# A change to a kernel

A Trainium2 kernel in Tile for eight cores. Each change is traced through the code before it is run; then its result is given, and at the end why.

## The inputs

From the reference program:

~~~python
D_MODEL = 1024
BATCH = 1
SEQ = 512
DEPTH = 1
CHUNK = 64
N_HEADS = 8
HEAD_DIM = 64
D_ATTN = N_HEADS * HEAD_DIM
LEFT_CHUNKS = 8
BAND = (LEFT_CHUNKS + 1) * CHUNK
REL_CLIP = 128
N_REL = 2 * REL_CLIP + 1
D_CONV = D_MODEL // 2
CONV_W = 31
N_BRANCH = 2
D_IN = 2 * D_CONV + 3 * D_ATTN + N_BRANCH * D_MODEL
PEER_HEADS = 8
PEER_NKEYS = 128
PEER_N = PEER_NKEYS * PEER_NKEYS
PEER_DQ = 256
PEER_DH = PEER_DQ // 2
PEER_TOPK = 16
PEER_BLOCK = 128
EPS = 1e-6
NEG_INF = -1e30
kernel_name = 'hybrid_conv_chunkattn_peer_adaln'
_drawn_inputs = setup_float32
def setup_float32(seed: int = 0) -> dict:
    key = jax.random.key(0)
    ks = jax.random.split(key, 24)
    f32 = jnp.float32
    def nrm(k, shape, scale):
        return jax.random.normal(k, shape, f32) * scale
    L, D = DEPTH, D_MODEL
    return {
        'x': nrm(ks[0], (BATCH, SEQ, D), 1.0),
        'c': nrm(ks[1], (BATCH, D), 1.0),
        'w_ada': nrm(ks[2], (L, D, 6 * D), 0.5 * D ** -0.5),
        'b_ada': nrm(ks[3], (L, 6 * D), 0.02),
        'norm1_g': 1.0 + nrm(ks[4], (L, D), 0.1),
        'norm2_g': 1.0 + nrm(ks[5], (L, D), 0.1),
        'w_in': nrm(ks[6], (L, D, D_IN), D ** -0.5),
        'conv_dw': nrm(ks[7], (L, CONV_W, D_CONV), CONV_W ** -0.5),
        'conv_b': nrm(ks[8], (L, D_CONV), 0.02),
        'conv_ln_g': 1.0 + nrm(ks[9], (L, D_CONV), 0.1),
        'conv_ln_b': nrm(ks[10], (L, D_CONV), 0.02),
        'w_conv_out': nrm(ks[11], (L, D_CONV, D), D_CONV ** -0.5),
        'q_norm_g': 1.0 + nrm(ks[12], (L, HEAD_DIM), 0.1),
        'k_norm_g': 1.0 + nrm(ks[13], (L, HEAD_DIM), 0.1),
        'rel_bias': nrm(ks[14], (L, N_HEADS, N_REL), 0.5),
        'w_attn_out': nrm(ks[15], (L, D_ATTN, D), D_ATTN ** -0.5),
        'w_out': nrm(ks[16], (L, D, D), D ** -0.5),
        'peer_wq': nrm(ks[17], (L, D, PEER_HEADS * PEER_DQ), D ** -0.5),
        'peer_keys': nrm(ks[18], (L, PEER_HEADS, 2, PEER_NKEYS, PEER_DH), PEER_DH ** -0.5),
        'peer_u': nrm(ks[19], (L, PEER_N, D), D ** -0.5),
        'peer_v': nrm(ks[20], (L, PEER_N, D), PEER_HEADS ** -0.5),
    }
def setup_float32(seed=0):
    import zlib
    import numpy as np
    out = dict(_drawn_inputs(seed))
    spreads = {}
    factors = {'b_ada': 4.096,
     'norm1_g': 4.14,
     'norm2_g': 2.697,
     'conv_b': 8.0,
     'conv_ln_g': 4.216,
     'conv_ln_b': 23.077,
     'q_norm_g': 8.0,
     'k_norm_g': 8.0,
     'rel_bias': 4.995}
    for name, (base, spread) in spreads.items():
        noise = np.random.default_rng([zlib.crc32(name.encode()), seed]).standard_normal(out[name].shape)
        drawn = base * np.exp(spread * noise) if base else spread * noise
        out[name] = __import__('jax').numpy.asarray(drawn.astype(out[name].dtype))
    for name, factor in factors.items():
        out[name] = (out[name] * factor).astype(out[name].dtype)
    return out
def setup_inputs():
    return {k: jnp.asarray(v).astype(jnp.bfloat16) for k, v in setup_float32(0).items()}
~~~

## The kernel

This version passes the check below. Parts that the changes do not touch are left out, as marked.

~~~python
from concourse import mybir
import concourse.bass as bass
from concourse.masks import make_identity
BF = mybir.dt.bfloat16
F32 = mybir.dt.float32
U32 = mybir.dt.uint32
ALU = mybir.AluOpType
AF = mybir.ActivationFunctionType
AX = mybir.AxisListType
EN = mybir.EngineType
GROUPS = [list(range(8))]
EPS = 1e-6
# ... lines 13 to 20 left out
def kernel(tc, ins, outs):
    nc = tc.nc
    V, S, T, P, Q = nc.vector, nc.scalar, nc.tensor, nc.gpsimd, nc.sync
    pid = nc.sync.partition_id()
    def exchange(dst, src, **kw):
        red = "reduce" in kw
        with tc.collective(replica_groups=GROUPS, shared_outs=[dst], shared_ins=[src] if red else [], sems=1) as cc:
            (r,) = cc.sems
            inc = cc.remote_dma_broadcast_einops(dst, src, remote_sem=r, **kw)
            cc.wait_inc(r, inc, acquire=[dst], acquire_for_writing=[src] if red else [])
    x, w_in = ins["x"], ins["w_in"]
    with tc.sbuf_pool(name="const", bufs=1) as cst, tc.sbuf_pool(name="big", bufs=1) as big, \
            tc.psum_pool(name="ps", bufs=8) as psp, tc.tile_pool(name="dr", bufs=1, space=bass.MemoryType.DRAM) as drp, \
            tc.manual_schedule(engines={EN.PE, EN.Activation, EN.DVE, EN.SP, EN.Pool}):
        def bank(dt=F32):
            return psp.tile([128, 512] if dt == F32 else [128, 1024], dt, tag="b", name="b")
        wa = big.tile([128, 16384], BF, tag="r1", name="xa")
        xt = wa[:, 6144:10240].rearrange("p (t n) -> p t n", t=4)
        wab = wa[:, 10240:12288].rearrange("p (b n) -> p b n", b=8)
        wqkv = wa[:, 12288:13824].rearrange("p (b n) -> p b n", b=8)
        wgt = wa[:, 13824:15872].rearrange("p (b n) -> p b n", b=8)
        wad = wa[:, 0:6144].rearrange("p (b n) -> p b n", b=8)
        ust = big.tile([128, 16, 1024], BF, tag="r2", name="ust")
        wy = big.tile([128, 16, 1024], BF, tag="wv", name="wy")
        wco, wao, wot = wy[:, 0:4, :], wy[:, 4:8, :], wy[:, 8:16, :]
        wqh = cst.tile([128, 8, 256], BF, name="wqh")
        keyT = cst.tile([128, 2, 128], BF, name="keyT")
        fr = tc.sbuf_pool(name="front", bufs=1)
        frp = fr.__enter__()
        ccol = frp.tile([128, 8], BF, name="ccol")
        S.dma_start(out=ccol[:], in_=ins["c"][0, :].rearrange("(p b) -> p b", b=8))
        brows = frp.tile([72, 128], BF, name="brows")
        rows_of = lambda n: ins[n][0, :].rearrange("(b p) -> b p", p=128)
# ... lines 54 to 70 stand in the diff
            wcol(wqkv[:, :, 64 * j:64 * j + 64], 1024 + 512 * j, 64)
        qkg = frp.tile([128, 2, 64], BF, name="qkg")
        for j, n in enumerate(("q_norm_g", "k_norm_g")):
            P.dma_start(out=qkg[:, j, :], in_=ins[n][0:1, :].to_broadcast([128, 64]))
        P.dma_start(out=brows[56:64, :], in_=rows_of("norm2_g"))
        P.dma_start(out=brows[64:68, :], in_=rows_of("conv_ln_g"))
        P.dma_start(out=brows[68:72, :], in_=rows_of("conv_ln_b"))
        cbrow = frp.tile([1, 64], BF, name="cbrow")
        xo = frp.tile([64, 1024], BF, name="xo")
        kst = frp.tile([128, 2, 128], BF, name="kst")
        def loads_a():
            for j in range(4):
                wcol(wab[:, :, 64 * j:64 * j + 64], 512 * (j // 2), 64)
# ... lines 84 to 103 stand in the diff
        V.tensor_copy(out=identf[:], in_=ident[:])
        flip = cst.tile([128, 128], BF, name="flip")
        P.memset(flip[:], 0.0)
        P.affine_select(out=flip[:], in_=flip[:], compare_op=ALU.not_equal, fill=1.0, base=-127,
                        pattern=[[1, 128]], channel_multiplier=1)
        onesf = cst.tile([128, 128], F32, name="onesf")
        V.memset(onesf[:], 1.0)
        onesb = cst.tile([128, 128], BF, name="onesb")
        V.memset(onesb[:], 1.0)
        meanb = cst.tile([128, 128], BF, name="meanb")
        V.memset(meanb[:], 1.0 / 1024)
        epst = cst.tile([128, 1], F32, name="epst")
        V.memset(epst[:], EPS)
        mhalf = cst.tile([128, 1], F32, name="mhalf")
        V.memset(mhalf[:], -0.5)
        dmy = cst.tile([128, 1], F32, name="dmy")
        iom = cst.tile([128, 128, 16], BF, name="iom")
        P.iota(iom[:], pattern=[[1, 128], [0, 16]], base=0, channel_multiplier=0, allow_small_or_imprecise_dtypes=True)
        cf = frp.tile([128, 3, 8], F32, name="cf")
        chl = frp.tile([128, 8, 2], BF, name="chl")
        S.activation(out=cf[:, 0, :], in_=ccol[:], func=AF.Tanh, scale=0.5)
        S.activation(out=dmy[:], in_=epst[:], func=AF.Sqrt)
        V.scalar_tensor_tensor(out=cf[:, 1, :], in0=cf[:, 0, :], scalar=1.0, in1=ccol[:], op0=ALU.add, op1=ALU.mult)
        V.tensor_scalar(out=cf[:, 2, :], in0=cf[:, 1, :], scalar1=0.5, scalar2=None, op0=ALU.mult)
        V.tensor_copy(out=chl[:, :, 0], in_=cf[:, 2, :])
        V.tensor_tensor(out=chl[:, :, 1], in0=cf[:, 2, :], in1=chl[:, :, 0], op=ALU.subtract)
        frow = frp.tile([1, 640], BF, name="frow")
        V.tensor_copy(out=frow[:, 0:384], in_=rb[:, 256:257].to_broadcast([1, 384]))
        for k in range(2):
            pf = bank()
            pc = bank(BF)
            T.transpose(pc[:, 0:1], rb[:, 128 - 128 * k:256 - 128 * k], ident[0:1, 0:1])
            rc = frp.tile([128, 1], BF, name="rc%d" % k)
            V.tensor_copy(out=rc[:], in_=pc[:, 0:1])
            T.matmul(pf[0:1, 0:128], lhsT=rc[:], rhs=flip[:], start=True, stop=True)
            V.tensor_copy(out=frow[:, 384 + 128 * k:512 + 128 * k], in_=pf[0:1, 0:128])
        fdr = drp.tile([1, 640], BF, name="fdr")
        Q.dma_start(out=fdr[:], in_=frow[:])
        mb = frp.tile([128, 512], BF, name="mb")
        fap = fdr[:]
        Q.dma_start(out=mb[:], in_=bass.AP(fap.tensor, fap.offset, [[1, 128], [1, 512]]))
        f1 = tc.sbuf_pool(name="f1", bufs=1)
        f1p = f1.__enter__()
        ss = frp.tile([128, 4], F32, name="ss")
        rs = frp.tile([128, 3, 4], F32, name="rs")
        rh = frp.tile([128, 4], BF, name="rh")
        junk = f1p.tile([128, 1024], BF, tag="rsb", name="junk")
        dg = f1p.tile([128, 4, 2, 128], BF, tag="dg", name="dg")
        pm = bank()
        def rms(t0, t1):
            for t in range(t0, t1):
                S.activation(out=junk[:], in_=xt[:, t, :], func=AF.Square, accum_out=ss[:, t:t + 1])
            r = slice(t0, t1)
            S.activation(out=rs[:, 0, r], in_=ss[:, r], func=AF.Sqrt, scale=1.0 / 1024, bias=epst[:])
            V.reciprocal(out=rs[:, 0, r], in_=rs[:, 0, r])
            V.tensor_copy(out=rh[:, r], in_=rs[:, 0, r])
            V.tensor_copy(out=rs[:, 1, r], in_=rh[:, r])
            V.tensor_tensor(out=rs[:, 2, r], in0=rs[:, 0, r], in1=rs[:, 1, r], op=ALU.subtract)
            for t in range(t0, t1):
                for z in range(2):
                    V.tensor_scalar(out=dg[:, t, z, :], in0=ident[:], scalar1=rs[:, 1 + z, t:t + 1], scalar2=None, op0=ALU.mult)
        def modcols(h):
            for k in range(3 * h, 3 * h + 3):
                for b in range(8):
                    T.matmul(pm[:, 2 * k:2 * k + 2], lhsT=wad[:, b, 128 * k:128 * k + 128], rhs=chl[:, b, :], start=b == 0, stop=b == 7)
        xrs = []
        def scaled(b, r):
            if b == len(xrs):
                xrs.append(bank())
            for t in r:
                for z in range(2):
                    T.matmul(xrs[b][:, 128 * t:128 * t + 128], lhsT=xt[:, t, 128 * b:128 * b + 128], rhs=dg[:, t, z, :], start=z == 0, stop=z == 1)
        pt = bank(BF)
        T.transpose(pt[:, 0:16], cw[:].rearrange("a b c -> a (b c)"), ident[0:16, 0:16])
        wtap = frp.tile([128, 16], F32, name="wtap")
        V.tensor_scalar(out=wtap[:], in0=pt[:, 0:16], scalar1=0.5, scalar2=None, op0=ALU.mult)
        id2 = frp.tile([128, 64], BF, name="id2")
        P.tensor_tensor(out=id2[:], in0=ident[:, 0:64], in1=ident[:, 64:128], op=ALU.add)
        dtap = frp.tile([128, 16, 64], BF, name="dtap")
        P.tensor_tensor(out=dtap[:], in0=id2[:].unsqueeze(1).to_broadcast([128, 16, 64]),
                        in1=wtap[:].unsqueeze(2).to_broadcast([128, 16, 64]), op=ALU.mult)
# ... lines 185 to 189 left out
        mc = frp.tile([128, 6], F32, name="mc")
        V.tensor_reduce(out=mc[:], in_=pm[:, 0:12].rearrange("p (k z) -> p k z", z=2), axis=AX.X, op=ALU.add)
        modx = cst.tile([128, 8, 6], F32, name="modx")
        exchange(modx[:], mc[:], repeat="R p f -> S p R f")
        V.tensor_copy(out=wab[0:1, 0, 0:1], in_=mc[0:1, 0:1])
        loads_a()
        rms(3, 4)
        pt = bank(BF)
        T.transpose(pt[:, 0:72], brows[:], ident[0:72, 0:72])
        bc = cst.tile([128, 72], F32, name="bc")
        V.tensor_copy(out=bc[:], in_=pt[:, 0:72])
        for b in range(4):
            scaled(b, range(3, 4))
        mod = cst.tile([128, 48], F32, name="mod")
        V.tensor_tensor(out=mod[:], in0=modx[:].rearrange("p r f -> p (r f)"), in1=bc[:, 0:48], op=ALU.add)
        a1 = cst.tile([128, 8], F32, name="a1")
        V.scalar_tensor_tensor(out=a1[:], in0=mod[:, 8:16], scalar=1.0, in1=bc[:, 48:56], op0=ALU.add, op1=ALU.mult)
        hh = f1p.tile([128, 8, 512], BF, name="hh")
        with tc.sbuf_pool(name="hp", bufs=5) as hp:
            h32s = []
            copier = [V.tensor_copy, V.tensor_copy, P.tensor_copy, S.copy, V.tensor_copy, P.tensor_copy, S.copy, V.tensor_copy]
            def wide(b):
                h32 = hp.tile([128, 512], F32, name="h32")
                S.activation(out=h32[:], in_=xrs[b][:], func=AF.Identity, scale=a1[:, b:b + 1], bias=mod[:, b:b + 1])
                h32s.append(h32)
            def low(b):
                for t in range(4):
                    T.matmul(pq[t][:, 0:128], lhsT=hls[b][:, 128 * t:128 * t + 128], rhs=wqkv[:, b, 0:128], start=False, stop=b == 7)
            hls = []
            for b in range(4):
                wide(b)
            pq = [bank() for _ in range(4)]
            copier[0](out=hh[:, 0, :], in_=h32s[0][:])
            for b in range(8):
                if b < 7:
                    copier[b + 1](out=hh[:, b + 1, :], in_=h32s[b + 1][:])
                hl = hp.tile([128, 512], BF, name="hl")
                hls.append(hl)
                V.tensor_tensor(out=hl[:], in0=h32s[b][:], in1=hh[:, b, :], op=ALU.subtract)
                for t in range(4):
                    T.matmul(pq[t][:, 0:192], lhsT=hh[:, b, 128 * t:128 * t + 128], rhs=wqkv[:, b, :], start=b == 0, stop=False)
                if b + 4 < 8:
                    scaled(b + 4, range(4))
                    wide(b + 4)
                if b > 0:
                    low(b - 1)
# ... lines 236 to 243 stand in the diff
        f2 = tc.sbuf_pool(name="f2", bufs=1, reuse_waits="tile")
        f2p = f2.__enter__()
        pab = [bank() for _ in range(2)]
# ... lines 247 to 262 stand in the diff
        tb = f1p.tile([128, 512], F32, tag="dg", name="tb")
        tb1 = f2p.tile([64, 512], F32, name="tb1")
        ta = f2p.tile([64, 512], F32, name="ta")
# ... lines 266 to 285 stand in the diff
                T.matmul(pg[:], lhsT=wgt[:, b, 128 * j:128 * j + 128], rhs=hh[:, b, :], start=b == 0, stop=b == 7)
# ... lines 287 to 301 stand in the diff
            for e in engines:
                i = next(ublk)
                pu = bank(BF)
                for b in range(8):
                    T.transpose(pu[:, 128 * b:128 * b + 128], ust[:, i, 128 * b:128 * b + 128], ident[:])
                (V.tensor_copy if e == "v" else S.copy)(out=ut[:, :, i, :], in_=pu[:].rearrange("p (b e) -> p b e", b=8))
        gr = frp.tile([128, 8, 2, 64], BF, name="gr")
        send = frp.tile([128, 2, 4, 64], BF, name="send")
        recv = frp.tile([64, 2, 8, 64], BF, name="recv")
        pr = wa[:, 0:2048].rearrange("p (t n) -> p t n", t=4)
        st = f2p.tile([128, 4, 3], F32, name="st")
        pcv = bank()
        def conv(t):
            for p in range(16):
# ... lines 316 to 357 stand in the diff
            T.transpose(pt[:, 64 * b:64 * b + 64], xo[:, 128 * b:128 * b + 128], ident[0:64, 0:64])
        S.copy(out=xoT[:], in_=pt[:, 0:512].rearrange("p (b l) -> p b l", b=8))
        V.scalar_tensor_tensor(out=a2[:], in0=mod[:, 32:40], scalar=1.0, in1=bc[:, 56:64], op0=ALU.add, op1=ALU.mult)
        V.tensor_scalar(out=ga1[:], in0=mod[:, 16:24], scalar1=0.5, scalar2=None, op0=ALU.mult)
        utr("s")
        bns = f2p.tile([64, 6], F32, name="bns")
        mv = f2p.tile([64, 4], F32, name="mv")
        rc_, ra_ = recv[:, 1].rearrange("p r c -> p (r c)"), recv[:, 0].rearrange("p r c -> p (r c)")
        V.bn_stats(out=bns[:], in_=rc_)
# ... lines 367 to 373 stand in the diff
        for j in range(4):
            T.transpose(pz[:, 64 * j:64 * j + 64], zc[:, 128 * j:128 * j + 128], ident[0:64, 0:64])
        lnb = lambda z: bc[:, 64 + 4 * z:68 + 4 * z].unsqueeze(2).to_broadcast([128, 4, 64])
        tz = f2p.tile([128, 4, 64], F32, name="tz")
        vz = f2p.tile([128, 4, 64], F32, name="vz")
# ... lines 379 to 398 stand in the diff
        m1 = f2p.tile([128, 8, 64], F32, name="m1")
        m2 = f2p.tile([128, 8, 64], F32, name="m2")
        mg = f2p.tile([128, 8, 64], BF, name="mg")
        v8 = lambda t: t[:, 0:512].rearrange("p (d l) -> p d l", d=8)
# ... lines 403 to 431 stand in the diff
        V.tensor_copy(out=keyT[:], in_=pk[:, 0:256].rearrange("p (a b) -> p a b", a=2))
# ... lines 433 to 453 stand in the diff
                ps = bank()
                for t in (2 * g, 2 * g + 1):
                    for z in range(2):
                        c = 256 * (t % 2) + 128 * z
                        T.matmul(ps[:, c:c + 128], lhsT=qT[:, z, 128 * t:128 * t + 128], rhs=keyT[:, z, :], start=True, stop=True)
                psc.append(ps)
            r2t = big.tile([128, 2, 8192], BF, tag="r2", name="r2t")
            A = r2t[:, 0].rearrange("p (i t) -> p i t", i=16)
            oh = r2t[:, 1].rearrange("p (a z n k) -> p a z n k", a=2, z=2, n=128)
            xw = big.tile([128, 2, 4, 8, 16, 16], BF, tag="r1", name="xw")
# ... lines 464 to 470 stand in the diff
            dsm = ex.tile([128, 16, 16], BF, name="dsm")
            pos, last = 0, 0
            for a0, na, nb in rows:
                for q in range(na):
                    P.memset(stm[:, a0 + q, :], float(pos + nb * q))
# ... lines 476 to 501 stand in the diff
                sv = lp.tile([128, m, 16], F32, name="sv")
                si = lp.tile([128, m, 16], U32, name="si")
                ws_ = [lp.tile([128, 128], F32, name="wk%d" % j, bufs=1) for j in range(m)]
                src = lambda j: psc[tiles[j // 2] // 2][:, 256 * (tiles[j // 2] % 2) + 128 * (j % 2):][:, 0:128]
                for j in range(m):
                    V.max(out=sv[:, j, 0:8], in_=src(j))
                for j in range(m):
                    V.match_replace(out=ws_[j][:], in_to_replace=sv[:, j, 0:8], in_values=src(j), imm_value=NEG)
                for j in range(m):
                    V.max(out=sv[:, j, 8:16], in_=ws_[j][:])
                for j in range(m):
                    V.max_index(out=si[:, j, 0:8], in_max=sv[:, j, 0:8], in_values=src(j))
                for j in range(m):
                    V.max_index(out=si[:, j, 8:16], in_max=sv[:, j, 8:16], in_values=ws_[j][:])
                sv4 = sv[:].rearrange("p (h z) a -> p h z a", z=2)
                cand = lp.tile([128, nt, 50], F32, name="cand")
                pos = 0
                for a0, na, nb in rows:
                    n = na * nb
                    V.tensor_tensor(out=cand[:, :, pos:pos + n].rearrange("p h (a b) -> p h a b", b=nb),
                                    in0=sv4[:, :, 0, a0:a0 + na].unsqueeze(3).to_broadcast([128, nt, na, nb]),
                                    in1=sv4[:, :, 1, 0:nb].unsqueeze(2).to_broadcast([128, nt, na, nb]), op=ALU.add)
                    pos += n
                sf = lp.tile([128, m, 16], BF, name="sf")
                P.tensor_copy(out=sf[:], in_=si[:])
                sf4 = sf[:].rearrange("p (h z) a -> p h z a", z=2)
                dl = lp.tile([128, nt, 16], BF, name="dl")
                P.tensor_copy(out=dl[:, :, 0:1], in_=sf4[:, :, 0, 0:1])
                P.tensor_tensor(out=dl[:, :, 1:16], in0=sf4[:, :, 0, 1:16], in1=sf4[:, :, 0, 0:15], op=ALU.subtract)
                dlm = lp.tile([128, nt, 16, 16], BF, name="dlm")
                P.tensor_copy(out=dlm[:], in_=dl[:].unsqueeze(3).to_broadcast([128, nt, 16, 16]))
                sfm = lp.tile([128, nt, 16, 16], BF, name="sfm")
                P.tensor_copy(out=sfm[:], in_=sf4[:, :, 1, :].unsqueeze(3).to_broadcast([128, nt, 16, 16]))
# ... lines 535 to 545 left out
                V.tensor_tensor(out=e[:], in0=top[:], in1=top[:, :, 0:1].to_broadcast([128, nt, 16]), op=ALU.subtract)
# ... lines 547 to 559 left out
                over = lambda t: t.unsqueeze(2).to_broadcast(g4)
                const = lambda t: t.unsqueeze(1).to_broadcast(g4)
                ak = "p h a k -> p h k a"
                V.tensor_tensor(out=ge[:], in0=over(tf[:]), in1=const(stm[:]), op=ALU.is_ge)
                V.tensor_tensor(out=pd[:], in0=ge[:], in1=const(dsm[:]), op=ALU.mult)
                with nc.allow_low_precision(reason="sums of key indices below 128 are exact"):
                    V.tensor_reduce(out=bk[:], in_=pd[:].rearrange(ak), axis=AX.X, op=ALU.add)
                    V.tensor_tensor(out=pd[:], in0=ge[:], in1=dlm[:], op=ALU.mult)
                    V.tensor_reduce(out=L[:, :, 0, :], in_=pd[:].rearrange(ak), axis=AX.X, op=ALU.add)
                    V.tensor_tensor(out=bk[:], in0=tf[:], in1=bk[:], op=ALU.subtract)
                    V.tensor_tensor(out=ge[:], in0=over(bk[:]), in1=const(iom[:, 0:16, :]), op=ALU.is_equal)
                    V.tensor_tensor(out=pd[:], in0=ge[:], in1=sfm[:], op=ALU.mult)
                    V.tensor_reduce(out=L[:, :, 1, :], in_=pd[:].rearrange(ak), axis=AX.X, op=ALU.add)
                V.tensor_reduce(out=es[:, 0, :], in_=e[:], axis=AX.X, op=ALU.add)
                V.reciprocal(out=es[:, 1, :], in_=es[:, 0, :])
                V.tensor_tensor(out=L[:, :, 2, :], in0=e[:], in1=es[:, 1, :].unsqueeze(2).to_broadcast([128, nt, 16]), op=ALU.mult)
                lr = lp.tile([16 * nt, 8, 48], BF, name="lr")
                exchange(lr[:], L[:].rearrange("p t q c -> p t (q c)"), rearrange="R (S k) t f -> S (t k) R f")
                return lr
            def lists(tiles, lr):
                n = 16 * len(tiles)
                pl = bank(BF)
                ls = lp.tile([n, 3, 8, 16], BF, name="ls")
                V.tensor_copy(out=ls[:], in_=lr[:].rearrange("p r (q c) -> p q r c", q=3))
                for q in range(3):
                    T.transpose(pl[:, n * q:n * q + n], ls[:, q].rearrange("p r c -> p (r c)"), ident[0:n, 0:n])
# ... lines 586 to 588 left out
            def onehots(t, lt, c):
                oi, oj = oh[:, t % 2, 0], oh[:, t % 2, 1]
                mid = lambda q: lt[:, q, 16 * c:16 * c + 16].unsqueeze(1).to_broadcast([128, 128, 16])
                V.tensor_tensor(out=oj, in0=iom[:], in1=mid(1), op=ALU.is_equal)
                V.tensor_tensor(out=oi, in0=iom[:], in1=mid(0), op=ALU.is_equal)
                V.tensor_tensor(out=oi, in0=oi, in1=mid(2), op=ALU.mult)
            def spread(t):
                oi, oj = oh[:, t % 2, 0], oh[:, t % 2, 1]
                for g in range(4):
                    pw = bank()
                    for q in range(4):
                        k = 4 * g + q
                        T.matmul(pw[:, 128 * q:128 * q + 128], lhsT=oj[:, :, k], rhs=oi[:, :, k], start=True, stop=True)
                    S.copy(out=xw[:, 0, t, :, :, 4 * g:4 * g + 4], in_=pw[:].rearrange("p (t c i) -> p c i t", t=4, c=8))
                f = lambda a: a.rearrange("p r i l -> p r (i l)")
                exchange(f(xw[:, 1, t]), f(xw[:, 0, t]), rearrange="R p S f -> S p R f")
            def gated(t):
                av = A[:, :, 128 * t:128 * t + 128].rearrange("p i (r k) -> p i r k", r=8)
                V.tensor_tensor(out=av, in0=av, in1=xw[:, 1, t].rearrange("p r i k -> p i r k"), op=ALU.mult)
            red = ex.tile([128, 1024], BF, name="red")
            fib = ex.tile([128, 1024], BF, name="fib")
            own = lambda a, t: a[32 * t:32 * t + 16, :]
            def down(t, n):
                acc = bank()
                for i in range(16):
                    T.matmul(acc[:], lhsT=A[:, i, 128 * t:128 * t + 128], rhs=vt[:, i, 512 * n:512 * n + 512], start=i == 0, stop=i == 15)
                return acc
            def reduced(t, accs, cols):
                part = lp.tile([128, 1024], BF, name="part", bufs=2)
                for c, acc in zip(cols, accs):
                    V.tensor_tensor(out=part[:, c:c + 512], in0=acc[:], in1=ga2[:, c:c + 512], op=ALU.mult)
                c = slice(cols[0], cols[-1] + 512)
                exchange(own(red, t)[:, c], part[:, c], reduce="R (S k) d -> S k d", op=ALU.add)
            def final(t, c0=0, c1=1024):
                c = slice(c0, c1)
                V.tensor_tensor(out=own(fib, t)[:, c], in0=own(red, t)[:, c], in1=own(x1k, t)[:, c], op=ALU.add)
                ev = every[32 * t:32 * t + 16, :, c]
                exchange(ev, own(fib, t)[:, c], repeat="R p f -> S p R f")
                Q.dma_start(out=outs[0][0, 128 * t:128 * t + 128, c].rearrange("(r k) d -> k r d", r=8), in_=ev)
# ... lines 628 to 636 stand in the diff
            onehots(0, lt, 0)
            acts(2)
            spread(0)
            onehots(1, lt, 1)
            acts(2)
            spread(1)
            gated(0)
            a00 = down(0, 0)
            onehots(2, lt, 2)
            spread(2)
            a01 = down(0, 1)
            gated(1)
            onehots(3, lt, 3)
            a10 = down(1, 0)
            reduced(0, [a00, a01], [0, 512])
            spread(3)
            a11 = down(1, 1)
            gated(2)
            final(0)
            a20 = down(2, 0)
            reduced(1, [a10, a11], [0, 512])
            a21 = down(2, 1)
            gated(3)
# ... lines 660 to 668 left out
~~~

## The check

Each version is built for the chip and then run in the instruction-level simulator with its race detector on. The run must end, and the outputs must be finite and agree with the reference within bounds. A version can fail by a data race, a semaphore race, a deadlock, NaN or inf, wrong values, a read of memory that it has not written, or a refusal by the build. The simulator fills memory that was never written with NaN and refuses most reads of bytes that still belong to an earlier tile. Tile gives a tile its slot at its first write; tiles of one tag take their slots in the order in which the code first writes them, while other ready work may be reordered; a deadlock over slots is found when the kernel is built.

## Change 1, to the kernel above

~~~diff
--- before.py
+++ after.py
@@ -54,17 +54,22 @@
         S.dma_start(out=brows[0:48, :], in_=rows_of("b_ada"))
         S.dma_start(out=brows[48:56, :], in_=rows_of("norm1_g"))
         rb = frp.tile([1, 257], BF, name="rb")
-        Q.dma_start(out=rb[:], in_=ins["rel_bias"][0, bass.ds(pid, 1), :])
         cw = frp.tile([16, 2, 64], BF, name="cw")
         P.memset(cw[:], 0.0)
-        Q.dma_start(out=cw[0:15, :, :], in_=ins["conv_dw"][0, 0:30, bass.ds(pid * 64, 64)].rearrange("(a b) c -> a b c", b=2))
-        Q.dma_start(out=cw[15:16, 0, :], in_=ins["conv_dw"][0, 30:31, bass.ds(pid * 64, 64)])
-        for t in range(3):
+        def load_x(t):
             Q.dma_start(out=xt[:, t, :], in_=x[0, 128 * t:128 * t + 128, :])
-        for h in range(2):
+        def load_ada(h):
             Q.dma_start(out=wad[:, :, 384 * h:384 * h + 384],
                         in_=ins["w_ada"][0, :, 384 * h:384 * h + 384].rearrange("(p b) n -> p b n", b=8))
-        Q.dma_start(out=xt[:, 3, :], in_=x[0, 384:512, :])
+        load_x(0)
+        Q.dma_start(out=rb[:], in_=ins["rel_bias"][0, bass.ds(pid, 1), :])
+        load_x(1)
+        Q.dma_start(out=cw[0:15, :, :], in_=ins["conv_dw"][0, 0:30, bass.ds(pid * 64, 64)].rearrange("(a b) c -> a b c", b=2))
+        load_x(2)
+        Q.dma_start(out=cw[15:16, 0, :], in_=ins["conv_dw"][0, 30:31, bass.ds(pid * 64, 64)])
+        load_ada(0)
+        load_ada(1)
+        load_x(3)
         def wcol(dst, base, n):
             Q.dma_start(out=dst, in_=w_in[0, :, bass.ds(pid * n + base, n)].rearrange("(b p) n -> p b n", p=128))
         for j in range(3):
@@ -84,20 +89,21 @@
             for j in range(2):
                 wcol(wgt[:, :, 128 * j:128 * j + 128], 2560 + 1024 * j, 128)
             Q.dma_start(out=cbrow[:], in_=ins["conv_b"][0:1, bass.ds(pid * 64, 64)])
-            for g in range(3):
-                load_u(g)
+            load_u(0)
             Q.dma_start(out=wao, in_=ins["w_attn_out"][0].rearrange("(b p) n -> p b n", p=128))
+            Q.dma_start(out=wco, in_=ins["w_conv_out"][0].rearrange("(b p) n -> p b n", p=128))
             for t in range(4):
                 Q.dma_start(out=xo[16 * t:16 * t + 16, :], in_=x[0, bass.ds(pid * 16 + 128 * t, 16), :])
             Q.dma_start(out=wot, in_=ins["w_out"][0].rearrange("(b p) n -> p b n", p=128))
-            Q.dma_start(out=wco, in_=ins["w_conv_out"][0].rearrange("(b p) n -> p b n", p=128))
+            load_u(1)
         def load_u(g):
             Q.dma_start(out=ust[:, 4 * g:4 * g + 4, :],
                         in_=ins["peer_u"][0, 512 * g:512 * g + 512, :].rearrange("(i j) d -> j i d", j=128))
         def loads_b():
-            load_u(3)
+            load_u(2)
             Q.dma_start(out=wqh[:], in_=ins["peer_wq"][0, :, bass.ds(pid * 256, 256)].rearrange("(b p) n -> p b n", p=128))
             Q.dma_start(out=kst[:], in_=ins["peer_keys"][0, bass.ds(pid, 1)].rearrange("h z k d -> k (h z) d"))
+            load_u(3)
         ident = cst.tile([128, 128], BF, name="ident")
         make_identity(nc, ident[:])
         identf = cst.tile([128, 128], F32, name="identf")
@@ -236,8 +242,15 @@
             low(7)
         qk = frp.tile([128, 4, 128], F32, name="qk")
         vv = frp.tile([128, 4, 64], BF, name="vv")
-        for t in range(4):
-            (S.copy if t % 2 else V.tensor_copy)(out=qk[:, t, :], in_=pq[t][:, 0:128])
+        ssq = frp.tile([128, 8], F32, name="ssq")
+        sq = f1p.tile([128, 8, 64], F32, tag="rsb", name="sq")
+        for t in range(2, 4):
+            V.tensor_copy(out=qk[:, t, :], in_=pq[t][:, 0:128])
+        for t in range(2):
+            for a in range(2):
+                S.activation(out=sq[:, 2 * t + a, :], in_=pq[t][:, 64 * a:64 * a + 64], func=AF.Square, accum_out=ssq[:, 2 * t + a:2 * t + a + 1])
+        for t in range(2):
+            V.tensor_copy(out=qk[:, t, :], in_=pq[t][:, 0:128])
         V.memset(mb[64:128, 448:512], -1.0e30)
         a2 = cst.tile([128, 8], F32, name="a2")
         ga1 = cst.tile([128, 8], F32, name="ga1")
@@ -247,16 +260,13 @@
         for j in (1, 0):
             for b in range(8):
                 T.matmul(pab[j][:], lhsT=wab[:, b, 128 * j:128 * j + 128], rhs=hh[:, b, :], start=b == 0, stop=b == 7)
-        sq = f1p.tile([128, 8, 64], F32, tag="rsb", name="sq")
         qk8 = qk[:].rearrange("p t (a d) -> p (t a) d", a=2)
-        V.tensor_tensor(out=sq[:], in0=qk8, in1=qk8, op=ALU.mult)
-        ssq = f2p.tile([128, 8], F32, name="ssq")
-        V.tensor_reduce(out=ssq[:], in_=sq[:], axis=AX.X, op=ALU.add)
-        rq = f2p.tile([128, 8], F32, name="rq")
-        S.activation(out=rq[:], in_=ssq[:], func=AF.Sqrt, scale=1.0 / 64, bias=epst[:])
-        gq = f2p.tile([128, 2, 64], F32, name="gq")
-        V.tensor_scalar(out=gq[:, 0, :], in0=qkg[:, 0, :], scalar1=0.125, scalar2=None, op0=ALU.mult)
-        V.tensor_copy(out=gq[:, 1, :], in_=qkg[:, 1, :])
+        V.tensor_tensor(out=sq[:, 4:8, :], in0=qk8[:, 4:8, :], in1=qk8[:, 4:8, :], op=ALU.mult)
+        V.tensor_reduce(out=ssq[:, 4:8], in_=sq[:, 4:8, :], axis=AX.X, op=ALU.add)
+        rq = f2p.tile([128, 4, 2], F32, name="rq")
+        S.activation(out=rq[:].rearrange("p t a -> p (t a)"), in_=ssq[:], func=AF.Sqrt, scale=1.0 / 64, bias=epst[:])
+        gq = f2p.tile([128, 64], F32, name="gq")
+        V.scalar_tensor_tensor(out=gq[:], in0=qkg[:, 0, :], scalar=0.125, in1=qkg[:, 1, :], op0=ALU.mult, op1=ALU.mult)
         V.reciprocal(out=rq[:], in_=rq[:])
         u2 = frp.tile([128, 544], BF, name="u2")
         P.memset(u2[:], 0.0)
@@ -266,20 +276,21 @@
         S.activation(out=tb[:], in_=pab[1][:], func=AF.Tanh, scale=0.5)
         S.activation(out=tb1[:], in_=tb[0:64, :], func=AF.Identity, bias=onesf[0:64, 0:1])
         S.copy(out=ta[:], in_=pab[0][0:64, :])
-        P.tensor_tensor(out=u2[0:64, 30:542], in0=tb1[:], in1=ta[:], op=ALU.mult)
         for t in range(4):
             S.copy(out=vv[:, t, :], in_=pq[t][:, 128:192])
-        qn = f2p.tile([128, 4, 2, 64], F32, name="qn")
-        V.tensor_tensor(out=sq[:], in0=qk8, in1=rq[:].unsqueeze(2).to_broadcast([128, 8, 64]), op=ALU.mult)
-        V.tensor_tensor(out=qn[:], in0=sq[:].rearrange("p (t a) d -> p t a d", a=2),
-                        in1=gq[:].unsqueeze(1).to_broadcast([128, 4, 2, 64]), op=ALU.mult)
-        hl6 = f2p.tile([128, 4, 3, 2, 64], BF, name="hl6")
-        V.tensor_copy(out=hl6[:, :, 0:2, 0, :], in_=qn[:])
-        V.tensor_tensor(out=hl6[:, :, 0, 1, :], in0=qn[:, :, 0, :], in1=hl6[:, :, 0, 0, :], op=ALU.subtract)
-        V.tensor_tensor(out=hl6[:, :, 2, 0, :], in0=qn[:, :, 1, :], in1=hl6[:, :, 1, 0, :], op=ALU.subtract)
-        V.tensor_copy(out=hl6[:, :, 1:3, 1, :], in_=hl6[:, :, 1:3, 0, :])
+        qn = f2p.tile([128, 2, 4, 64], F32, name="qn")
+        hl5 = f2p.tile([128, 4, 5, 64], BF, name="hl5")
+        qk4 = qk[:].rearrange("p t (a d) -> p t a d", a=2)
+        P.tensor_tensor(out=qn[:, 0], in0=qk4[:, :, 0, :], in1=rq[:, :, 0:1].to_broadcast([128, 4, 64]), op=ALU.mult)
+        P.tensor_copy(out=hl5[:, :, 0, :], in_=qn[:, 0])
+        P.tensor_tensor(out=hl5[:, :, 1, :], in0=qn[:, 0], in1=hl5[:, :, 0, :], op=ALU.subtract)
+        V.tensor_tensor(out=qn[:, 1], in0=qk4[:, :, 1, :], in1=gq[:].unsqueeze(1).to_broadcast([128, 4, 64]), op=ALU.mult)
+        V.tensor_tensor(out=qn[:, 1], in0=qn[:, 1], in1=rq[:, :, 1:2].to_broadcast([128, 4, 64]), op=ALU.mult)
+        V.tensor_copy(out=hl5[:, :, 2, :], in_=qn[:, 1])
+        V.tensor_copy(out=hl5[:, :, 3, :], in_=hl5[:, :, 2, :])
+        V.tensor_tensor(out=hl5[:, :, 4, :], in0=qn[:, 1], in1=hl5[:, :, 2, :], op=ALU.subtract)
         V.scalar_tensor_tensor(out=u2[64:128, 29:541], in0=tb[64:128, :], scalar=1.0, in1=pab[0][64:128, :], op0=ALU.add, op1=ALU.mult)
-        gs = f2p.tile([128, 2, 512], BF, name="gs")
+        gs = frp.tile([128, 2, 512], BF, name="gs")
         def gate(j):
             pg = bank()
             for b in range(8):
@@ -287,15 +298,14 @@
             S.activation(out=gs[:, j, :].rearrange("p (s t k) -> p s t k", s=8, t=4),
                          in_=pg[:].rearrange("p (t s k) -> p s t k", t=4, s=8), func=AF.Tanh, scale=0.5)
         gate(0)
+        P.tensor_tensor(out=u2[0:64, 30:542], in0=tb1[:], in1=ta[:], op=ALU.mult)
         qkT = f2p.tile([128, 3, 512], BF, name="qkT")
-        for j in range(3):
+        for j in (1, 2, 0):
+            w = 64 if j == 2 else 128
             pt = bank(BF)
             for t in range(4):
-                T.transpose(pt[:, 128 * t:128 * t + 128], hl6[:, t, j, :, :].rearrange("p a d -> p (a d)"), ident[:])
-            if j == 1:
-                S.copy(out=qkT[:, j, :], in_=pt[:, 0:512])
-            else:
-                V.tensor_copy(out=qkT[:, j, :], in_=pt[:, 0:512])
+                T.transpose(pt[0:w, 128 * t:128 * t + 128], hl5[:, t, 2 * j:2 * j + w // 64, :].rearrange("p a d -> p (a d)"), ident[:])
+            (S.copy if j == 2 else V.tensor_copy)(out=qkT[0:w, j, :], in_=pt[0:w, 0:512])
         ut = big.tile([128, 8, 16, 128], BF, tag="ut", name="ut")
         ublk = iter(range(16))
         def utr(*engines):
@@ -316,42 +326,52 @@
                 T.matmul(pcv[:, 64 * t:64 * t + 64], lhsT=u2[:, 128 * t + 2 * p:128 * t + 2 * p + 128], rhs=dtap[:, p, :], start=p == 0, stop=False)
             T.matmul(pcv[:, 64 * t:64 * t + 64], lhsT=onesb[0:1, :], rhs=cbrow[:], start=False, stop=True)
         conv(0)
-        conv(1)
-        for t in range(4):
+        def score(t):
             n = 128 * t + 128
             psc = bank()
             T.matmul(psc[:, 0:n], lhsT=qkT[:, 0, 128 * t:n], rhs=qkT[:, 1, 0:n], start=True, stop=False)
-            T.matmul(psc[:, 0:n], lhsT=qkT[:, 0, 128 * t:n], rhs=qkT[:, 2, 0:n], start=False, stop=False)
+            T.matmul(psc[:, 0:n], lhsT=qkT[0:64, 0, 128 * t:n], rhs=qkT[0:64, 2, 0:n], start=False, stop=False)
             T.matmul(psc[:, 0:n], lhsT=flip[:], rhs=mb[:, 512 - n:512], start=False, stop=True)
             V.tensor_reduce(out=st[:, t, 0:1], in_=psc[:, 0:n], axis=AX.X, op=ALU.max, negate=True)
             S.activation(out=pr[:, t, 0:n], in_=psc[:, 0:n], func=AF.Exp, bias=st[:, t, 0:1], accum_out=st[:, t, 1:2])
-        conv(2)
-        conv(3)
-        S.copy(out=send[:, 1], in_=pcv[:, 0:256].rearrange("p (t c) -> p t c", t=4))
-        exchange(recv[:, 1], send[:, 1], rearrange="R (S k) t c -> S (t k) R c")
-        V.reciprocal(out=st[:, :, 2], in_=st[:, :, 1])
         pT = wa[:, 2048:4096].rearrange("p (t k n) -> p t k n", t=4, k=4)
-        po = bank()
         def turn(t):
             pt = bank(BF)
             for k in range(t + 1):
                 T.transpose(pt[:, 128 * k:128 * k + 128], pr[:, t, 128 * k:128 * k + 128], ident[:])
             V.tensor_copy(out=pT[:, t, 0:t + 1, :], in_=pt[:, 0:128 * t + 128].rearrange("p (k q) -> p k q", q=128))
+        for t in range(4):
+            score(t)
+        conv(1)
+        conv(2)
         turn(0)
+        turn(1)
+        conv(3)
+        S.copy(out=send[:, 1], in_=pcv[:, 0:256].rearrange("p (t c) -> p t c", t=4))
+        exchange(recv[:, 1], send[:, 1], rearrange="R (S k) t c -> S (t k) R c")
+        turn(2)
+        turn(3)
+        po = bank()
         for t in range(4):
-            if t < 3:
-                turn(t + 1)
             for k in range(t + 1):
                 T.matmul(po[:, 64 * t:64 * t + 64], lhsT=pT[:, t, k, :], rhs=vv[:, k, :], start=k == 0, stop=k == t)
+        V.reciprocal(out=st[:, :, 2], in_=st[:, :, 1])
         V.tensor_tensor(out=send[:, 0], in0=po[:, 0:256].rearrange("p (t c) -> p t c", t=4),
                         in1=st[:, :, 2:3].to_broadcast([128, 4, 64]), op=ALU.mult)
         exchange(recv[:, 0], send[:, 0], rearrange="R (S k) t c -> S (t k) R c")
         gate(1)
-        exchange(gr[:], gs[:], rearrange="R p g (S l) -> S p R g l")
         f2.__exit__(None, None, None)
         f1.__exit__(None, None, None)
         f2 = tc.sbuf_pool(name="f3", bufs=1, reuse_waits="tile")
         f2p = f2.__enter__()
+        ga2 = cst.tile([128, 1024], F32, name="ga2")
+        for n in range(2):
+            pg = bank()
+            for j in range(4):
+                dga = f2p.tile([128, 128], F32, name="dga%d" % j)
+                P.tensor_scalar(out=dga[:], in0=identf[:], scalar1=mod[:, 40 + 4 * n + j:41 + 4 * n + j], scalar2=None, op0=ALU.mult)
+                T.matmul(pg[:, 128 * j:128 * j + 128], lhsT=onesf[:], rhs=dga[:], start=True, stop=True)
+            S.copy(out=ga2[:, 512 * n:512 * n + 512], in_=pg[:])
         xoT = cst.tile([128, 8, 64], F32, name="xoT")
         pt = bank(BF)
         for b in range(8):
@@ -367,7 +387,18 @@
         V.bn_aggr(out=mv[:, 0:2], in_=bns[:])
         P.tensor_scalar(out=mv[:, 2:3], in0=mv[:, 1:2], scalar1=EPS, scalar2=None, op0=ALU.add)
         P.tensor_tensor(out=mv[:, 3:4], in0=mv[:, 2:3], in1=mhalf[0:64, :], op=ALU.pow)
-        utr("s", "s")
+        exchange(gr[:], gs[:], rearrange="R p g (S l) -> S p R g l")
+        V.tensor_copy(out=ust[0:1, 8, 0:1], in_=recv[0:1, 0, 0, 0:1])
+        loads_b()
+        pa = bank(BF)
+        for j in range(4):
+            T.transpose(pa[:, 64 * j:64 * j + 64], ra_[:, 128 * j:128 * j + 128], ident[0:64, 0:64])
+        aT = f2p.tile([128, 4, 64], BF, name="aT")
+        V.tensor_copy(out=aT[:], in_=pa[:, 0:256].rearrange("p (j l) -> p j l", j=4))
+        pya, pyc = bank(), bank()
+        for d in range(8):
+            for j in range(4):
+                T.matmul(pya[:, 64 * d:64 * d + 64], lhsT=wao[:, j, 128 * d:128 * d + 128], rhs=aT[:, j, :], start=j == 0, stop=j == 3)
         zc = f2p.tile([64, 512], BF, name="zc")
         V.tensor_scalar(out=zc[:], in0=rc_, scalar1=mv[:, 0:1], scalar2=mv[:, 3:4], op0=ALU.subtract, op1=ALU.mult)
         pz = bank(BF)
@@ -379,20 +410,10 @@
         V.tensor_tensor(out=vz[:], in0=pz[:, 0:256].rearrange("p (j l) -> p j l", j=4), in1=lnb(0), op=ALU.mult)
         V.tensor_tensor(out=vz[:], in0=vz[:], in1=lnb(1), op=ALU.add)
         S.activation(out=tz[:], in_=vz[:], func=AF.Tanh, scale=0.5)
-        V.tensor_copy(out=ust[0:1, 12, 0:1], in_=recv[0:1, 0, 0, 0:1])
-        loads_b()
-        pa = bank(BF)
-        for j in range(4):
-            T.transpose(pa[:, 64 * j:64 * j + 64], ra_[:, 128 * j:128 * j + 128], ident[0:64, 0:64])
-        aT = f2p.tile([128, 4, 64], BF, name="aT")
-        V.tensor_copy(out=aT[:], in_=pa[:, 0:256].rearrange("p (j l) -> p j l", j=4))
         yT = f2p.tile([128, 4, 64], BF, name="yT")
         V.scalar_tensor_tensor(out=yT[:], in0=tz[:], scalar=1.0, in1=vz[:], op0=ALU.add, op1=ALU.mult)
         S.activation(out=dmy[:], in_=epst[:], func=AF.Sqrt)
-        pya, pyc = bank(), bank()
-        for d in range(8):
-            for j in range(4):
-                T.matmul(pya[:, 64 * d:64 * d + 64], lhsT=wao[:, j, 128 * d:128 * d + 128], rhs=aT[:, j, :], start=j == 0, stop=j == 3)
+        utr("s")
         for d in range(8):
             for j in range(4):
                 T.matmul(pyc[:, 64 * d:64 * d + 64], lhsT=wco[:, j, 128 * d:128 * d + 128], rhs=yT[:, j, :], start=j == 0, stop=j == 3)
@@ -403,29 +424,35 @@
         V.scalar_tensor_tensor(out=m2[:], in0=gr[:, :, 1, :], scalar=1.0, in1=v8(pya), op0=ALU.add, op1=ALU.mult)
         V.scalar_tensor_tensor(out=m1[:], in0=gr[:, :, 0, :], scalar=1.0, in1=v8(pyc), op0=ALU.add, op1=ALU.mult)
         V.scalar_tensor_tensor(out=mg[:], in0=m1[:], scalar=0.5, in1=m2[:], op0=ALU.mult, op1=ALU.add)
-        utr("s", "s", "s")
-        pw = bank()
+        utr("s", "s")
+        pw = [bank(), bank()]
         for d in range(8):
             for j in range(8):
-                T.matmul(pw[:, 64 * d:64 * d + 64], lhsT=wot[:, j, 128 * d:128 * d + 128], rhs=mg[:, j, :], start=j == 0, stop=j == 7)
+                T.matmul(pw[d // 4][:, 64 * (d % 4):64 * (d % 4) + 64], lhsT=wot[:, j, 128 * d:128 * d + 128], rhs=mg[:, j, :], start=j == 0, stop=j == 7)
         x1T = cst.tile([128, 8, 64], F32, name="x1T")
-        bc8 = lambda t: t.unsqueeze(2).to_broadcast([128, 8, 64])
-        V.tensor_tensor(out=m1[:], in0=v8(pw), in1=bc8(ga1[:]), op=ALU.mult)
-        V.tensor_tensor(out=x1T[:], in0=m1[:], in1=xoT[:], op=ALU.add)
+        bch = lambda t, n: t[:, 4 * n:4 * n + 4].unsqueeze(2).to_broadcast([128, 4, 64])
         s1 = f2p.tile([128, 8, 64], BF, name="s1")
-        S.activation(out=s1[:], in_=x1T[:], func=AF.Square)
-        V.tensor_tensor(out=m2[:], in0=x1T[:], in1=bc8(a2[:]), op=ALU.mult)
+        for n in range(2):
+            h = slice(4 * n, 4 * n + 4)
+            V.tensor_tensor(out=m1[:, h], in0=pw[n][:, 0:256].rearrange("p (d l) -> p d l", d=4), in1=bch(ga1, n), op=ALU.mult)
+            V.tensor_tensor(out=x1T[:, h], in0=m1[:, h], in1=xoT[:, h], op=ALU.add)
+            S.activation(out=s1[:, h], in_=x1T[:, h], func=AF.Square)
+        utr("s", "s")
         pss = bank()
         for d in range(8):
             T.matmul(pss[:, 0:64], lhsT=meanb[:], rhs=s1[:, d, :], start=d == 0, stop=d == 7)
+        for n in range(2):
+            V.tensor_tensor(out=m2[:, 4 * n:4 * n + 4], in0=x1T[:, 4 * n:4 * n + 4], in1=bch(a2, n), op=ALU.mult)
         r2 = f2p.tile([128, 64], F32, name="r2")
         S.activation(out=r2[:], in_=pss[:, 0:64], func=AF.Sqrt, bias=epst[:])
         V.reciprocal(out=r2[:], in_=r2[:])
-        V.tensor_tensor(out=m1[:], in0=m2[:], in1=r2[:].unsqueeze(1).to_broadcast([128, 8, 64]), op=ALU.mult)
         h2 = cst.tile([128, 8, 64], BF, name="h2")
-        V.tensor_tensor(out=h2[:], in0=m1[:], in1=bc8(mod[:, 24:32]), op=ALU.add)
-        h2a = cst.tile([128, 8, 8, 64], BF, name="h2a")
-        exchange(h2a[:].rearrange("p r b l -> p r (b l)"), h2[:].rearrange("p b l -> p (b l)"), repeat="R p f -> S p R f")
+        h2a = cst.tile([128, 2, 8, 4, 64], BF, name="h2a")
+        for n in range(2):
+            h = slice(4 * n, 4 * n + 4)
+            V.tensor_tensor(out=m1[:, h], in0=m2[:, h], in1=r2[:].unsqueeze(1).to_broadcast([128, 4, 64]), op=ALU.mult)
+            V.tensor_tensor(out=h2[:, h], in0=m1[:, h], in1=mod[:, 24 + 4 * n:28 + 4 * n].unsqueeze(2).to_broadcast([128, 4, 64]), op=ALU.add)
+            exchange(h2a[:, n].rearrange("p r b l -> p r (b l)"), h2[:, h].rearrange("p b l -> p (b l)"), repeat="R p f -> S p R f")
         pk = bank(BF)
         for j in range(2):
             T.transpose(pk[:, 128 * j:128 * j + 128], kst[:, j, :], ident[:])
@@ -433,21 +460,30 @@
         rest = 16 - next(ublk)
         ublk = iter(range(16 - rest, 16))
         utr(*("vs" * 8)[:rest])
+        x1p = f2p.tile([128, 8, 4, 32], F32, name="x1p")
+        P.memset(x1p[:], 0.0)
+        P.tensor_copy(out=x1p[:, :, :, 0:16], in_=x1T[:].rearrange("p d (t k) -> p d t k", t=4))
+        x1k = cst.tile([128, 1024], F32, name="x1k")
+        for n in range(2):
+            px = bank()
+            for j in range(4):
+                T.transpose(px[:, 128 * j:128 * j + 128], x1p[:, 4 * n + j].rearrange("p t k -> p (t k)"), identf[:])
+            S.copy(out=x1k[:, 512 * n:512 * n + 512], in_=px[:])
         S.activation(out=dmy[:], in_=epst[:], func=AF.Gelu)
         f2.__exit__(None, None, None)
         fr.__exit__(None, None, None)
         with tc.sbuf_pool(name="ex", bufs=1, reuse_waits="tile") as ex, tc.sbuf_pool(name="lp", bufs=1, reuse_waits="tile") as lp:
             vt = big.tile([128, 16, 1024], BF, tag="wv", name="vt")
-            P.tensor_copy(out=vt[0:1, 0, 0:1], in_=h2a[0:1, 0, 0, 0:1])
+            P.tensor_copy(out=vt[0:1, 0, 0:1], in_=h2a[0:1, 0, 0, 0, 0:1])
             for i in range(0, 16, 4):
                 Q.dma_start(out=vt[:, i:i + 4, :],
                             in_=ins["peer_v"][0, 128 * i:128 * i + 512, :].rearrange("(i j) d -> j i d", j=128))
-            h2t = h2a[:].rearrange("p r b (t k) -> p b t r k", t=4)
+            h2t = [h2a[:, b // 4, :, b % 4, :].rearrange("p r (t k) -> p t r k", t=4) for b in range(8)]
             qT = ex.tile([128, 2, 512], BF, name="qT")
             for z in range(2):
                 pqq = bank()
                 for b in range(8):
-                    T.matmul(pqq[:], lhsT=wqh[:, b, 128 * z:128 * z + 128], rhs=h2t[:, b], start=b == 0, stop=b == 7)
+                    T.matmul(pqq[:], lhsT=wqh[:, b, 128 * z:128 * z + 128], rhs=h2t[b], start=b == 0, stop=b == 7)
                 (S.copy if z else V.tensor_copy)(out=qT[:, z, :], in_=pqq[:])
             psc = []
             for g in range(2):
@@ -464,7 +500,7 @@
             def act(i):
                 pa = bank()
                 for b in range(8):
-                    T.matmul(pa[:], lhsT=ut[:, b, i, :], rhs=h2t[:, b], start=b == 0, stop=b == 7)
+                    T.matmul(pa[:], lhsT=ut[:, b, i, :], rhs=h2t[b], start=b == 0, stop=b == 7)
                 S.activation(out=A[:, i, :], in_=pa[:], func=AF.Gelu)
             rows = [(0, 1, 16), (1, 1, 8), (2, 1, 5), (3, 1, 4), (4, 1, 3), (5, 3, 2), (8, 8, 1)]
             stm = ex.tile([128, 16, 16], BF, name="stm")
@@ -476,26 +512,6 @@
                     P.memset(dsm[:, a0 + q, :], float(pos + nb * q - last))
                     last = pos + nb * q
                 pos += na * nb
-            x1p = ex.tile([128, 8, 4, 32], F32, name="x1p")
-            P.memset(x1p[:], 0.0)
-            P.tensor_copy(out=x1p[:, :, :, 0:16], in_=x1T[:].rearrange("p d (t k) -> p d t k", t=4))
-            dga = ex.tile([128, 8, 128], F32, name="dga")
-            for j in range(8):
-                P.tensor_scalar(out=dga[:, j], in0=identf[:], scalar1=mod[:, 40 + j:41 + j], scalar2=None, op0=ALU.mult)
-            def rows_x1():
-                for n in range(2):
-                    px = bank()
-                    for j in range(4):
-                        T.transpose(px[:, 128 * j:128 * j + 128], x1p[:, 4 * n + j].rearrange("p t k -> p (t k)"), identf[:])
-                    S.copy(out=x1k[:, 512 * n:512 * n + 512], in_=px[:])
-            def rows_ga2():
-                for n in range(2):
-                    pg = bank()
-                    for j in range(4):
-                        T.matmul(pg[:, 128 * j:128 * j + 128], lhsT=onesf[:], rhs=dga[:, 4 * n + j], start=True, stop=True)
-                    S.copy(out=ga2[:, 512 * n:512 * n + 512], in_=pg[:])
-            x1k = cst.tile([128, 1024], F32, name="x1k")
-            ga2 = cst.tile([128, 1024], F32, name="ga2")
             def route(tiles, mid):
                 nt = len(tiles)
                 m = 2 * nt
@@ -628,9 +644,7 @@
             nxt = iter(range(16))
             acts = lambda n: [act(next(nxt)) for _ in range(n)]
             lr = route([0, 1, 2, 3], lambda: acts(7))
-            rows_x1()
             acts(3)
-            rows_ga2()
             acts(2)
             lt = lists([0, 1, 2, 3], lr)
             every = big.tile([128, 8, 1024], BF, tag="ut", name="every")
~~~

### Trace

1. Hunks in order.
   - Loads: `load_x`/`load_ada` reorder SP loads into `xt`, `rb`, `cw`, `wad`.
   - `loads_a`/`loads_b`: `load_u(2)` moves to `loads_b`; `wco` goes earlier.
   - `qk`: `ssq` moves to `frp`, `sq` (tag `rsb`) is written earlier, and ScalarE squares `pq[0:2]`.
   - Norm: `rq` is [128,4,2], `gq` merged, `hl5` replaces `hl6`; `gs` moves to `frp`.
   - `qkT`: order 1, 2, 0, with j=2 on 64 partitions.
   - Attention: `score(t)`, `turn`, `conv` reordered; the `gr` exchange moves past the pool exits.
   - f3: `ga2`, `dga`, later `x1p`, `x1k` move in.
   - `pa`/`pya`: earlier. `pw`: two banks. `h2a`: [128,2,8,4,64], two exchanges; `h2t` becomes a list.

2. Loads. Is every helper defined before its call? `load_u` is defined after `loads_a` but before the call `loads_a()`. The trips load x tiles 0, 1, 2, then 3, and both `wad` halves, so the byte set is unchanged. The `cw` memset precedes both `cw` DMAs in code, and Tile tracks that overlap.

3. `ust` groups. `load_u(0)` and `load_u(1)` fill blocks 0–7; `loads_b` fills 8–11 and 12–15. Does a `utr` read block 8 before `loads_b`? The calls are one "s" (block 0) before `loads_b`, then one (1), two (2, 3), two (4, 5). Then `next(ublk)` gives 6, `rest` = 10, and the iterator restarts at 6 and runs to 15. All loads stand earlier in code. The token `ust[0:1, 8, 0:1]` lies in group 2, is overwritten by `load_u(2)`, and no one reads it first.

4. Squares. For t=0 and 1, `S.activation(... accum_out=ssq[:, 2 * t + a...])` writes columns 0..3; VectorE reduces `sq[:, 4:8]` to columns 4..7. All eight are written before `S.activation(out=rq..., in_=ssq[:]` reads them. Rows 4..7 of `qk8` are t=2, 3, copied first by VectorE. Meanwhile ScalarE reads `pq[0]`, `pq[1]`, which are other banks. The later copies of `pq[0:2]` could meet ScalarE in one bank; the Trainium skill states that two engines reading one bank × quadrant collide. These accesses belong to one PSUM tile, and Tile serializes same-bank pairs, so an order exists.

5. Tag `rsb`: `junk` is 2048 bytes, and `sq` 8·64·4 = 2048. `junk` is last written by `rms(3, 4)` on ScalarE, before the first square on ScalarE. The slot can be released.

6. Norm algebra. The old score was (q·rq·gq·0.125)·(k·rk·gk). Now `gq` holds 0.125·gq·gk and multiplies k alone, which gives the same product. `rq` flattened as (t a) matches `ssq` index 2t+a; `rq[:, :, 0:1]` serves q and `1:2` serves k. All Pool operands (`qk4`, `rq`, `qn`, `hl5`) are in SBUF, so the lack of PSUM access does not bite.

7. Split parts. `hl5` holds q_hi, q_lo, k_hi, k_hi, k_lo. j=1 takes 2:4, j=2 takes 4:5 with w=64, j=0 takes 0:2. The first matmul gives (q_hi+q_lo)·k_hi; the second, on `qkT[0:64, 0]` and `qkT[0:64, 2]`, gives q_hi·k_lo. Missing is q_lo·k_lo, about 2^-17 of the score; with scores of at most some hundreds that is thousandths in the exponent. Partitions 64–127 of `qkT[:, 2]` are unwritten, but are they read? Both operands stop at 64. The K=64 matmul shares row groups 0–1 with its neighbours and MATMULs complete in program order, so the different-row-tiles collision is absent.

8. Engine order. Does an engine wait on something behind itself? Pool runs `qn`, two `hl5` ops, then the `u2[0:64]` product, needing `tb1` and `ta` from ScalarE. ScalarE needs `pab` from PE. PE goes gate(0), transposes 1, 2, 0, then conv(0), needing `u2` from Pool and VectorE. No chain returns to a later instruction. VectorE does `qkT` copies 1 and 0; ScalarE does 2.

9. Banks, eight slots. Up to the `tb` activation, `pq[0..3]`, `pab[0..1]` are live: six. `pg` and the first `pt` make eight; the second `pt` needs a release, and the `vv` copies and the `u2[64:128]` read stand before it. In attention `pcv`, four `psc` and the `turn` banks fit, each `psc` having its readers inside `score`. Later `pya` is written, then `pz`, then `pyc`; the creation order differs, but slots come at first write, and few are live.

10. `pr` takes `wa[:, 0:2048]`, `pT` `2048:4096`; both lie under `wad`, whose `modcols` reads precede `mc`. Reordered `turn(t)` reads `pr[:, t]` after `score(t)`; `po` matmuls read `pT` after all four turns. `st[:, :, 2]` is written before the send product.

11. `gs` after pool exit. Both `f2` and `f1` close before `exchange(gr[:], gs[:])`. Is `gs` overlaid by f3 tiles? `gs = frp.tile(...)` puts it in the front pool, which closes at `fr.__exit__`, well after the m1/m2 reads of `gr`.

12. Space at `hp`, where `frp` grew by 2080. `big` is 4·32768 = 131072. `cst`: 4096+512+256+512+256+512+256+256+96+4096+192+288+192+32+64+4096+2048+2048+1024+8192+4096 = 33120. `frp`: up to `kst` 4032, to `rh` 6656, to `mc` 8928, `qk`/`vv`/`ssq` 11520, `u2` 12608, `gs` 14656, `gr` 16704, `send` 17728, `recv` 19776. `f1` 2048+2048+8192 = 12288; `hp` 5·2048+5·1024 = 15360. Sum 211616 against about 212,800: about 1,200 to spare, on the printed tiles. Lines 13–20 and 185–189 are unseen and not guessed. f2 (about 12.1 KB over `f1`) and f3 (about 16.7 KB) are below the 27648 of `f1`+`hp`; `ex` shrinks.

13. `ga2`: `dga0..3` are written by Pool from `identf` and `mod[:, 40..47]`, complete since the `mod` add. For n=1 Pool waits for the n=0 matmuls, which PE has already passed. `x1p` is memset, filled from `x1T`, transposed and copied before `f2.__exit__`. `ga2` and `x1k` are first read in `reduced` and `final`, from `cst`.

14. `pw`: d=0..3 fill `pw[0]` columns 0–255, d=4..7 `pw[1]`. Groups within a bank are sequential, so a later start clears only bits of finished groups. VectorE reads `pw[0]` while PE writes another bank. `s1` halves are both written before the `pss` loop; `m2` is rewritten after `mg` read it.

15. `h2a`: `h2a[:, n]` is [128,8,4,64], sent as 256 elements per peer from `h2[:, h]`. `h2t[b]` takes `[:, b // 4, :, b % 4, :]`: b=0 is half 0 slot 0, b=5 half 1 slot 1, b=7 half 1 slot 3. Its order p, t, r, k equals the old one. The `vt` token reads half 0 only; it merely delays the load, and b≥4 matmuls depend on the second exchange's own acquire.

16. Weighing. No fault followed from any step. The thinnest point is space at `hp`, closed by the sum in step 12. The riskiest new access is `gs` read after the pool exits, closed by `gs = frp.tile([128, 2, 512], BF, name="gs")`. The forecast is that the version passes.

Verdict before the run: it passes the check (chance of passing: 82 in 100).

### Result

The version passed the check.

## Why change 1 passed

A near version deadlocked:

~~~text
concourse.bass_interp.DeadlockException: Deadlock detected!
Core 0, ins I-749, BassTilePoolBoundary (release boundary of pool f2) from kernel.py::363 deadlocked waiting for instruction I-814, InstRemoteDMABroadcastHostgenTriggerAnt from kernel.py::29 to complete in instruction I-749
Core 0, ins I-749, BassTilePoolBoundary (release boundary of pool f2) from kernel.py::363 deadlocked waiting for instruction I-1985, BassTileRelease from test.py::541 to start in instruction I-749
[cut]
~~~

From that version to this one:

~~~diff
--- before.py
+++ after.py
@@ -291,5 +291,5 @@
         V.tensor_tensor(out=hl5[:, :, 4, :], in0=qn[:, 1], in1=hl5[:, :, 2, :], op=ALU.subtract)
         V.scalar_tensor_tensor(out=u2[64:128, 29:541], in0=tb[64:128, :], scalar=1.0, in1=pab[0][64:128, :], op0=ALU.add, op1=ALU.mult)
-        gs = f2p.tile([128, 2, 512], BF, name="gs")
+        gs = frp.tile([128, 2, 512], BF, name="gs")
         def gate(j):
             pg = bank()
~~~

The place where it could most easily have broken is the moved line `exchange(gr[:], gs[:], rearrange="R p g (S l) -> S p R g l")`. It now stands after `f2.__exit__(None, None, None)`, in the f3 part, while `gate(0)` and `gate(1)` fill `gs` before that exit. A pool's closing boundary waits until every use of its tiles is done. A use issued after the exit can then leave the boundary waiting on work behind it. The message shows this rule.

Here `gs = frp.tile([128, 2, 512], BF, name="gs")` puts the buffer in the front pool, which closes at `fr.__exit__`, after the exchange and after the reads of `gr`. The boundary of f2 therefore has no tie to the exchange.

In the near version the only differing line is `gs = f2p.tile(...)`. Its message has I-749, the release boundary of pool f2, waiting for I-814, a remote DMA broadcast, to complete, and for the tile release I-1985 to start. Counted in the printed lines, kernel.py::363 is `f2.__exit__(None, None, None)` and kernel.py::29 is the broadcast inside `exchange`. Of the exchanges that the code issues after that exit, only the one that sends `gs` touches a tile of f2, so I-814 is that exchange. I-1985 is likely the release of `gs`; the message names no buffer. The rest of the cycle is cut; the higher number of I-814 fits its place behind the boundary in the code.

On a chip. No chip run of this version is shown, and a pass in the simulator leaves that open.

The trace in hindsight. Step 11 decided it: it saw that both pools close before the exchange and closed on the `frp` line. It asked only "Is `gs` overlaid by f3 tiles?"; the near run shows that the danger was a deadlock at the boundary of f2, and the same line removes both.



The recount of step 12 gives 211616 of about 212,800 bytes, about 1,200 to spare. That sum counts the printed tiles only and leaves out the unseen lines, as the step said; the pass settles that the build fits. Step 7's "scores of at most some hundreds" was a guess; the pass settles that dropping q_lo·k_lo stays within the check on these inputs. The bank order of step 9 and the engine order of step 8 are settled for the simulator.

To carry over. When a change moves an exchange past a pool's `__exit__`, check that its source and destination tiles come from a pool that closes after the exchange; otherwise the closing boundary can wait on an instruction that is issued behind it.
